# A change to a kernel

A Trainium2 kernel in raw Bass. Each change is traced through the code before it is run; then its result is given, and at the end why.

## The inputs

From the reference program:

~~~python
D_MODEL = 2048
BATCH = 1
SEQ = 512
DEPTH = 1
HEAD_DIM = 128
MOBA_HEADS = 8
MOBA_WIDTH = MOBA_HEADS * HEAD_DIM
MOBA_BLOCK = 256
MOBA_TOPK = 3
MOBA_QROWS = 128
ROPE_THETA = 500000.0
ROPE_DIM = HEAD_DIM // 4
DN_HEADS = 8
DN_KEY_DIM = 128
DN_VAL_DIM = 128
DN_QK_WIDTH = DN_HEADS * DN_KEY_DIM
DN_V_WIDTH = DN_HEADS * DN_VAL_DIM
DN_CONV_WIDTH = 4
DN_CHUNK = 64
MOE_GROUPS = 4
MOE_EXPERTS_PER_GROUP = 8
MOE_EXPERTS = MOE_GROUPS * MOE_EXPERTS_PER_GROUP
MOE_TOPK = 2
MOE_FF = 512
MOE_ROWS = 128
NORM_EPS = 1e-6
N_MOD = 6
IN_SPLITS = (MOBA_WIDTH, MOBA_WIDTH, MOBA_WIDTH, 2 * DN_QK_WIDTH + DN_V_WIDTH, DN_V_WIDTH,
             DN_HEADS, DN_HEADS, D_MODEL, D_MODEL)
IN_WIDTH = 3 * MOBA_WIDTH + 2 * DN_QK_WIDTH + 2 * DN_V_WIDTH + 2 * DN_HEADS + 2 * D_MODEL
kernel_name = "hybrid_moba_gdn_hmoe_block"
~~~

The reference program's inputs, by name, type and shape:

~~~text
x: float32 [1, 512, 2048]
c: float32 [1, 2048]
positions: int32 [1, 512]
w_ada: float32 [1, 2048, 12288]
b_ada: float32 [1, 12288]
norm_mix_pre: float32 [1, 2048]
norm_mix_post: float32 [1, 2048]
norm_ffn_pre: float32 [1, 2048]
norm_ffn_post: float32 [1, 2048]
w_in: float32 [1, 2048, 11280]
conv_w: float32 [1, 4, 3072]
dn_a_log: float32 [1, 8]
dn_dt_bias: float32 [1, 8]
dn_out_norm: float32 [1, 128]
w_branch_moba: float32 [1, 1024, 2048]
w_branch_delta: float32 [1, 1024, 2048]
w_out: float32 [1, 2048, 2048]
router_group_w: float32 [1, 2048, 4]
router_group_b: float32 [1, 4]
router_expert_w: float32 [1, 2048, 32]
router_expert_b: float32 [1, 32]
expert_w_gate: float32 [1, 32, 2048, 512]
expert_w_up: float32 [1, 32, 2048, 512]
expert_w_down: float32 [1, 32, 512, 2048]
~~~

## The kernel

This version passes the check below. Parts that the changes do not touch are left out, as marked.

~~~python
from contextlib import ExitStack, contextmanager
import numpy as np
import concourse.bass as bass
from concourse import mybir
F32 = mybir.dt.float32
F32R = mybir.dt.float32r
I32 = mybir.dt.int32
ALU = mybir.AluOpType
ACT = mybir.ActivationFunctionType
AX = mybir.AxisListType.X
P = 128
SEQ = 512
D = 2048
ND = D // P
NT = SEQ // P
HD = 128
HEADS = 8
WIDTH = HEADS * HD
ROPE = HD // 4
# ... lines 20 to 29 left out
COLS = 512
# ... lines 31 to 43 left out
(C_ID, C_ONES, C_CUM, C_TAIL, C_DEC, C_CAUSAL, C_RANK, C_ROT, C_LEV) = (0, 1, 2, 3, 4, 5, 6, 7, 8)
# ... lines 45 to 61 left out
    planes = np.ascontiguousarray(c.transpose(1, 0, 2))
# ... lines 63 to 71 left out
        self.eng, self.sem, self.base, self.off = eng, sem, 0, 0
    def do(self, ins):
        ins.then_inc(self.sem, 1)
        self.off += 1
        return ins
    def sync(self, but=0):
        self.eng.wait_ge(self.sem, self.base + (self.off - but))
    def link(self, ins):
        self.do(ins)
        self.sync()
    @contextmanager
    def loop(self, n, per):
        base, off = self.base, self.off
        with self.eng.Fori(0, n) as i:
            self.base, self.off = i * per + (base + off), 0
            yield i
            assert self.off == per, f"this loop signals {self.off} times a turn"
        self.base, self.off = base, off + n * per
class Carve:
    def __init__(self, *areas):
        self.areas = [[x, 0] for x in areas]
    def take(self, shape):
        n = int(np.prod(shape[1:]))
        for area in self.areas:
            x, at = area
            if at + n <= x.shape[1]:
                area[1] += n
                part = x[:, at:at + n]
                if len(shape) == 3:
                    part = part.rearrange("p (a b) -> p a b", a=shape[1])
                return part
        raise ValueError("the areas are full")
# ... lines 104 to 107 left out
        self.tb, self.sb, self.xb = banks
# ... lines 109 to 131 left out
def build(nc, a, out, dram):
    ctx = ExitStack()
    with ctx:
        starts = {}
        def sb(name, shape, dt=F32):
            starts[name] = -(-nc.sbuf_base // 32) * 32
            return ctx.enter_context(nc.sbuf_tensor(name, shape, dt))
        def rounded(name, shape):
            return nc.alloc_sbuf_tensor_at(name + "_r", shape, F32R, offset=starts[name])
        def sem(name):
            return ctx.enter_context(nc.semaphore(name))
        proj_t = dram("proj_t", [18, NT, P, SEQ])
        proj_n = dram("proj_n", [NT, P, 4 * COLS])
        mod_rows = dram("mod_rows", [16, COLS])
        T_QA, T_KA, T_DN, T_GA, T_GB = 0, 2, 4, 10, 14
        planes = sb("planes", [P, N_CONST, P])
        small = sb("small", [P, 64])
        half_pi = sb("half_pi", [P, 1])
        eps = sb("eps", [P, 1])
# ... lines 151 to 157 left out
        cos_t = sb("cos_t", [ROPE, SEQ])
        sin_t = sb("sin_t", [ROPE, SEQ])
        ba = sb("ba", [P, NT, 2 * HEADS])
        raw = [sb(f"raw{i}", [P, SLOT]) for i in range(4)]
# ... lines 162 to 166 left out
        area_1, area_2 = area[:, 0:ND, :], area[:, ND:2 * ND, :]
        stage = sb("stage", [P, 4, COLS])
        acc = sb("acc", [P, 2, COLS])
        x_all = sb("x_all", [P, NT, D])
# ... lines 171 to 182 left out
        ang_mem = sb("ang_mem", [P, SLOT])
# ... lines 184 to 186 left out
        ps = [ctx.enter_context(nc.psum_tensor(f"ps{i}", [P, 512], F32)) for i in range(8)]
        ident = planes[:, C_ID, :]
# ... lines 189 to 195 left out
        s_used = sem("s_used")
# ... lines 197 to 206 left out
        s_ev_a = sem("s_ev_a")
        s_ev_v = sem("s_ev_v")
# ... lines 209 to 215 left out
        s_dve = sem("s_dve")
        s_pool = sem("s_pool")
# ... lines 218 to 220 left out
        x_v = a["x"][0].rearrange("(t p) d -> p t d", p=P)
        yb_t = dram("yb_t", [HEADS, P, SEQ])
# ... lines 223 to 283 left out
        s_ot_out = sem("s_ot_out")
# ... lines 285 to 289 left out
        def column(x, h):
            return x[:, :, bass.ds(h, 1)].broadcast_to([P, NT, HD])
        def plane(c):
            return planes[:, c:c + 1, :].broadcast_to([P, NT, P])
        PARTS = [
            (IN_DN, T_DN, 4, False, 12), (IN_DN + 4 * COLS, T_DN + 4, 2, False, None),
            (IN_Z, 2, 2, True, None), (IN_VA, 0, 2, True, None),
# ... lines 297 to 312 stand in the diff
        s_at_in = [sem(f"s_at_in{i}") for i in range(2)]
        s_rot = sem("s_rot")
        s_roped = sem("s_roped")
        s_sc = sem("s_sc")
        s_nmax = sem("s_nmax")
        s_exp = sem("s_exp")
        s_prob = sem("s_prob")
        s_pt = sem("s_pt")
# ... lines 321 to 327 stand in the diff
        merged = x_all[:, :, :].rearrange("p m (k n) -> p (m k) n", n=SEQ)
        y_nat = x_all
        gate_in = sb("gate_in", [P, 4, SEQ])
        s_yl = sem("s_yl")
        s_yh = sem("s_yh")
        s_ysplit = sem("s_ysplit")
        s_gate = [sem(f"s_gate{i}") for i in range(2)]
        s_gsig = sem("s_gsig")
        s_merged = sem("s_merged")
        rows4 = dram("rows4", [4, D])
        x1_s = dram("x1_s", [SEQ, D])
        u2_s = dram("u2_s", [SEQ, D])
        yb_s = dram("yb_s", [2 * SEQ, D])
        NB = EXPERTS + MAX_OVER
        table = dram("table", [P * (NB + 1), 1], I32)
# ... lines 343 to 356 stand in the diff
        s_xin2 = sem("s_xin2")
        s_res = sem("s_res")
        s_rooty = sem("s_rooty")
        s_x1 = sem("s_x1")
        s_root1 = sem("s_root1")
        s_u2 = sem("s_u2")
        s_x1_out = sem("s_x1_out")
        s_u2_out = sem("s_u2_out")
        s_u2t = sem("s_u2t")
        s_u2t_out = sem("s_u2t_out")
# ... lines 367 to 369 left out
        s_table = sem("s_table")
# ... lines 371 to 377 left out
        both = rt.take([P, NT, EXPERTS])
# ... lines 379 to 391 left out
        fill = sb("fill", [P, NB + 1], I32)
# ... lines 393 to 396 left out
        NO_ROW = 1 << 20
# ... lines 398 to 453 left out
        def _(sp):
# ... lines 455 to 491 left out
            def merge_slot(c, s):
                sp.wait_ge(s_used, (c + N_IN) * 4 + (s + 1))
                sp.dma_start(raw[s][:, :].rearrange("p (t n) -> p t n", t=4),
                             (w_moba, w_delta)[s // 2][:, 4 * (s % 2):4 * (s % 2) + 4, bass.ds(c * COLS, COLS)]).then_inc(s_slot[s], 16)
            for s in range(4):
                merge_slot(0, s)
            for b in range(4):
                sp.wait_ge(s_stored[b], 16 * N_IN)
            sp.wait_ge(s_pool, 1)
            blocks = proj_t.rearrange("c b p n -> (c b) p n")[T_DN * 4:(T_DN + 6) * 4].rearrange("(j h) p n -> h p j n", j=3)
            with sp.Fori(0, HEADS // 2) as i:
                sp.wait_ge(s_silu, i * 6)
                for par in range(2):
                    sp.dma_start(dn_xin[par][:, :, PAD:PAD + SEQ],
                                 blocks[bass.ds(i * 2 + par, 1)].rearrange("a p j n -> (a p) j n")).then_inc(s_dn_in, 16)
                sp.wait_ge(s_on, i * 2)
                for par in range(2):
# ... lines 509 to 514 stand in the diff
                    sp.wait_ge(s_av, i * 2 + (par + 1))
# ... lines 516 to 524 stand in the diff
            with sp.Fori(0, 4) as c:
                for s in range(4):
                    sp.wait_ge(s_used, (c + (N_IN + 4)) * 4 + (s + 1))
                    sp.dma_start(raw[s][:, :].rearrange("p (t n) -> p t n", t=4),
                                 w_out[:, 4 * s:4 * s + 4, bass.ds(c * COLS, COLS)]).then_inc(s_slot[s], 16)
            sp.dma_start(w_r[:, :, 0:GROUPS], a["router_group_w"][0].rearrange("(t p) n -> p t n", p=P)).then_inc(s_rowb, 16)
# ... lines 531 to 544 stand in the diff
                    src = a[("expert_w_gate", "expert_w_up")[s // 4]][0, bass.ds(e, 1), (s % 4) * 4 * P:(s % 4 + 1) * 4 * P, :]
                    sp.dma_start(m_raw[s].rearrange("p (t n) -> p t n", t=4),
                                 src.rearrange("a (t p) n -> p (a t) n", p=P)).then_inc(s_mslot[s], 16)
                else:
# ... lines 549 to 556 stand in the diff
            with sp.Fori(1, EXPERTS) as j:
                for s in range(12):
# ... lines 559 to 561 left out
            with sp.If(n_blocks > EXPERTS):
                with sp.Fori(EXPERTS, n_blocks) as j:
# ... lines 564 to 580 left out
        def _(pool):
# ... lines 582 to 603 left out
            ins.then_inc(s_pool, 1)
            with pool.Fori(0, HEADS // 2) as i:
# ... lines 606 to 613 left out
                        pool.tensor_tensor(tiles(d.c_lev[n % 2]), tiles(d.n_t), plane(C_LEV + 1 + n), ALU.mult).then_inc(s_clev, 1)
                for par, d in enumerate(dn_heads):
# ... lines 616 to 631 stand in the diff
            pool.dma_start(br[:, :, :], a["b_ada"][0, 2 * D:6 * D].rearrange("(v t p) -> t v p", v=4, p=P)).then_inc(s_mr, 16)
            for n, g in enumerate(("norm_mix_post", "norm_ffn_pre", "norm_ffn_post")):
# ... lines 634 to 648 stand in the diff
                pool.indirect_dma_start(out=table, out_offset=bass.IndirectOffsetOnAxis(ap=place_i[:, n:n + 1], axis=0),
                                        in_=id_i[:, n:n + 1], in_offset=None,
                                        bounds_check=P * (NB + 1) - 1, oob_is_err=False).then_inc(s_table, 16)
# ... lines 652 to 658 stand in the diff
            pool.wait_ge(s_route_v, 6)
            n_blocks = pool.value_load(plan[0:1, MAX_OVER:MAX_OVER + 1], min_val=EXPERTS, max_val=NB)
            def gather(j, n):
                pool.tensor_copy(g_idx[:, :], tok_i[:, bass.ds(j, 1)]).then_inc(s_gi, 1)
                pool.wait_ge(s_gi, n)
                pool.nop(nofuse=True)
# ... lines 665 to 690 left out
        def _(pe):
# ... lines 692 to 696 left out
            def mod_columns(c, n, par):
                pe.wait_ge(s_acc, n)
                for j in range(4):
                    mm = pe.matmul(ps[6][:, bass.ds(c * 4 + j, 1)], acc[:, par, j * P:(j + 1) * P],
# ... lines 701 to 706 left out
            for t in range(ND):
                if t >= 4:
                    pe.wait_ge(s_uhi, t - 3)
                for m in range(NT):
                    tr = pe.transpose(ps[t % 4][:, m * P:(m + 1) * P], x_all[:, m, t * P:(t + 1) * P], ident)
# ... lines 712 to 714 left out
            for m in range(NT):
                tok = slice(m * P, (m + 1) * P)
                for t in range(ND):
                    mm = split3(pe, ps[5][:, m * 16:(m + 1) * 16], u_hi[:, t, tok], u_lo[:, t, tok],
# ... lines 719 to 723 left out
            for col0, row0, n, natural, ada0 in PARTS:
                with pe.Fori(0, n) as c:
                    for s in range(4):
                        pe.wait_ge(s_lo, (c + done) * 4 + (s + 1))
                        for b in range(4):
                            if s == 0:
                                pe.wait_ge((s_ev_a, s_ev_v)[b // 2], (c + done) * 2 + (b % 2 + 1))
                            for t in range(4):
                                cols = slice(t * COLS, (t + 1) * COLS)
                                part = slice(t * COLS + b * P, t * COLS + (b + 1) * P)
                                w_lo = raw_r[s]
                                k = 4 * s + t
                                first, last = k == 0, k == ND - 1
                                if natural:
                                    tok = slice(b * P, (b + 1) * P)
                                    mm = split3(pe, ps[b][:, :], u_hi[:, k, tok], u_lo[:, k, tok],
# ... lines 740 to 803 left out
            def dn_level(i, n):
# ... lines 805 to 812 left out
                for par, d in enumerate(dn_heads):
# ... lines 814 to 816 left out
                    mm = per_tile(d.tb, d.x_sb, d.inv_t)
                    if n < NL - 1:
                        mm = per_tile(d.sb, d.inv_t, d.x_sb)
# ... lines 820 to 852 left out
            pe.wait_ge(s_ev_a, 2 * N_IN + 2)
            pe.wait_ge(s_ev_v, 2 * N_IN + 2)
            with pe.Fori(0, HEADS // 2) as i:
# ... lines 856 to 862 left out
                for c in range(NC):
                    if c:
                        dn_scan_w(i, c)
# ... lines 866 to 899 stand in the diff
                        for t in range(4):
                            part = slice(t * COLS + b * P, t * COLS + (b + 1) * P)
                            k = (s % 2) * 4 + t
                            y = (s // 2) * HEADS + k
                            mm = split3(pe, ps[b + 4 * (s // 2)][:, :], hi[s % 2][:, part], raw_r[s][:, part],
                                        yh[:, y, :], yl[:, y, :], k == 0, k == HEADS - 1)
# ... lines 906 to 912 stand in the diff
                    pe.wait_ge(s_lo, (c + (N_IN + 4)) * 4 + (s + 1))
                    for b in range(4):
                        if s == 0:
                            pe.wait_ge((s_ev_a, s_ev_v)[b // 2], (c + N_IN) * 2 + (b % 2 + 1))
                        tok = slice(b * P, (b + 1) * P)
                        for t in range(4):
                            cols = slice(t * COLS, (t + 1) * COLS)
                            k = 4 * s + t
                            mm = split3(pe, ps[b][:, :], yh[:, k, tok], yl[:, k, tok],
                                        hi[s % 2][:, cols], raw_r[s][:, cols], k == 0, k == ND - 1)
                        if s == 3 and b < 3:
# ... lines 924 to 941 stand in the diff
            mm.then_inc(s_logit, 1)
            pe.wait_ge(s_route_v, 3)
            for m in range(NT):
                for k in range(m):
                    pe.matmul(ps[5][:, m * EXPERTS:(m + 1) * EXPERTS], ones, both[:, k, :], start=k == 0, stop=False)
                pe.matmul(ps[5][:, m * EXPERTS:(m + 1) * EXPERTS], planes[:, C_RANK, :], both[:, m, :], start=m == 0, stop=True)
            for m in range(NT):
                mm = pe.matmul(ps[6][:, 0:EXPERTS], ones, both[:, m, :], start=m == 0, stop=m == NT - 1)
            mm.then_inc(s_route_pe, 1)
            pe.wait_ge(s_route_v, 4)
            pe.transpose(ps[7][0:EXPERTS, 0:P], cnt[:, 1, :], ident).then_inc(s_route_pe, 1)
# ... lines 953 to 955 left out
            def block_transposes(n):
                for q in range(4):
                    if q >= 2:
                        pe.wait_ge(s_xelo, n + (q - 1))
                    for t in range(4):
                        tr = pe.transpose(ps[2 + q % 2][:, t * P:(t + 1) * P], xg[:, (4 * q + t) * P:(4 * q + t + 1) * P], ident)
# ... lines 962 to 966 left out
            with pe.Fori(0, n_blocks) as j:
                for s in range(8):
# ... lines 969 to 972 left out
                    for t in range(4):
                        cols = slice(t * COLS, (t + 1) * COLS)
                        k = 4 * (s % 4) + t
                        mm = split3(pe, ps[s // 4][:, :], xe_hi[:, k, :], xe_lo[:, k, :],
# ... lines 977 to 981 left out
                for t in range(NF):
                    tr = pe.transpose(ps[0][:, t * P:(t + 1) * P], h_e[:, t * P:(t + 1) * P], ident)
                tr.then_inc(s_ht, 1)
                pe.wait_ge(s_htlo, j + 1)
                for s in range(8, 12):
                    pe.wait_ge(s_mlo, j * 12 + (s + 1))
                    for b in range(4):
# ... lines 989 to 991 left out
                        mm = split3(pe, ps[4 + b][:, :], ht_hi[:, s - 8, :], ht_lo[:, s - 8, :],
# ... lines 993 to 997 left out
        def _(act):
# ... lines 999 to 1020 left out
            for t in range(ND):
# ... lines 1022 to 1026 left out
                act.activation(u_hi[:, t, :], ps[t % 4][:, :], ACT.Identity, scale=a_col[:, 0, t:t + 1],
                               bias=mod_col[:, t:t + 1]).then_inc(s_uhi, 1)
# ... lines 1029 to 1063 left out
            with act.Fori(0, HEADS // 2) as i:
# ... lines 1065 to 1092 left out
                for par, d in enumerate(dn_heads):
                    act.wait_ge(s_uw, count(i, 1, 0, par))
                    act.copy(d.u_sol, d.tb[:, :]).then_inc(s_u, 1)
# ... lines 1096 to 1098 left out
                for par, d in enumerate(dn_heads):
                    act.wait_ge(s_sd, count(i, NC, NC - 1, par))
                    act.activation(d.n_t, d.tb[:, :], ACT.Square).then_inc(s_osq, 1)
                for par, d in enumerate(dn_heads):
                    act.wait_ge(s_oms, count(i, 1, 0, par))
                    act.activation(d.o_ms, d.o_ms, ACT.Sqrt, scale=1.0 / HD, bias=eps[:, :]).then_inc(s_oroot, 1)
                for par, d in enumerate(dn_heads):
                    act.wait_ge(s_ot, count(i, 1, 0, par))
# ... lines 1107 to 1128 stand in the diff
                    act_split(s % 4, (c + (N_ADA1 + N_IN + s // 4)) * 16 + 16, (c + N_IN) * 4 + (s + 3))
                    if s <= 2:
                        sigmoid_row(c, s - 1)
                for b in (2, 3):
                    sigmoid_row(c, b)
            act.wait_ge(s_used, 4 + 4 * (N_IN + 4))
            act.wait_ge(s_merged, 4 + 16)
            for q in range(4):
                act.copy(yh[:, 4 * q:4 * q + 4, :], merged[:, 4 * q:4 * q + 4, :]).then_inc(s_yh, 1)
            def project_out(c, last):
                for s in range(1, 4 if last else 5):
                    act_split(s % 4, (c + (N_ADA1 + N_IN + 4 + s // 4)) * 16 + 16, (c + (N_IN + 4)) * 4 + (s + 3))
# ... lines 1141 to 1162 stand in the diff
            act.activation(r1[:, 4, :], r1[:, 4, :], ACT.Exp).then_inc(s_route_a, 1)
            def expert_hi(j, x):
                act.wait_ge(s_mslot[x % 12], j * 16 + (mslot_base[x % 12] + 16 * (x // 12) + 16))
                act.wait_ge(s_mused, j * 12 + (x + 9))
                act.copy(m_hi[x % 4], m_raw[x % 12]).then_inc(s_mhi, 1)
            def rows_hi(n):
# ... lines 1169 to 1175 stand in the diff
            n_blocks = act.value_load(plan[0:1, MAX_OVER:MAX_OVER + 1], min_val=EXPERTS, max_val=NB)
            rows_hi(0)
            with act.Fori(0, n_blocks) as j:
# ... lines 1179 to 1186 left out
                act.copy(ht_hi.rearrange("p a b -> p (a b)"), ps[0][:, :]).then_inc(s_hthi, 1)
# ... lines 1188 to 1198 left out
        def _(dve):
# ... lines 1200 to 1218 left out
            def accumulate(ring, s, par, slot_done, used):
                for t in range(4):
# ... lines 1221 to 1224 left out
                    else:
                        ins = dve.scalar_tensor_tensor(acc[:, par, :], w, cond[:, k:k + 1], acc[:, par, :], ALU.mult, ALU.add)
# ... lines 1227 to 1291 left out
            with ch.loop(HEADS // 2, 54) as i:
                dve.wait_ge(s_dn_in, i * 32 + 32)
                for j in (1, 0, 2):
                    for k in range(CONV):
                        for par, d in enumerate(dn_heads):
# ... lines 1297 to 1300 left out
                            else:
                                ch.sync(but=0 if par and k == CONV - 1 else 1)
                                ins = dve.scalar_tensor_tensor(d.cv[:, j, :], src, w, d.cv[:, j, :], ALU.mult, ALU.add)
# ... lines 1304 to 1326 left out
                for par, d in enumerate(dn_heads):
                    dve.wait_ge(s_eg, count(i, 1, 0, par))
                    for t in range(NT):
                        c = slice(t * P, (t + 1) * P)
                        ins = dve.scalar_tensor_tensor(d.dec[:, c], d.xb[:, c], gcum[:, t, bass.ds(i * 2 + par, 1)], planes[:, C_DEC, :],
# ... lines 1332 to 1359 left out
                for n in range(NL):
                    for par, d in enumerate(dn_heads):
                        dve.wait_ge(s_corr, count(i, NL, n, par))
                        dve.wait_ge(s_inv if n else s_first, count(i, NL if n else 1, n - 1 if n else 0, par))
                        ins = dve.tensor_tensor(d.inv_t, d.inv_t, d.tb[:, :], ALU.subtract)
                        if n < NL - 1:
                            ch.do(ins)
                            ins = dve.tensor_tensor(d.inv, d.inv, d.sb[:, :], ALU.subtract)
# ... lines 1368 to 1394 left out
                for par, d in enumerate(dn_heads):
                    dve.wait_ge(s_osq, count(i, 1, 0, par))
                    dve.tensor_reduce(d.o_ms, tiles(d.n_t), AX, ALU.add).then_inc(s_oms, 1)
                for par, d in enumerate(dn_heads):
                    dve.wait_ge(s_oroot, count(i, 1, 0, par))
                    ch.do(dve.reciprocal(d.o_ms, d.o_ms))
                for par, d in enumerate(dn_heads):
                    ch.sync(but=1)
                    ch.do(dve.tensor_tensor(tiles(d.o_out), tiles(d.tb[:, :]), d.o_ms.rearrange("p (t a) -> p t a", a=1).broadcast_to([P, NT, HD]), ALU.mult))
# ... lines 1404 to 1433 stand in the diff
            with ch.loop(4, 8) as c:
                for s in range(4):
                    dve_split((s + 1) % 4, (c + N_IN) * 4 + (s + 2))
                for b in range(4):
                    g = gate_in[:, (b % 2) * 2, :], gate_in[:, (b % 2) * 2 + 1, :]
                    dve.wait_ge(s_gsig, c * 4 + (b + 1))
                    if b < 3:
                        dve.wait_ge(s_bank, (c + N_IN) * 3 + (b + 1))
                    else:
                        dve.wait_ge(s_used, (c + N_IN) * 4 + 8)
                    ch.do(dve.tensor_tensor(g[0], g[0], ps[b][:, :], ALU.mult))
                    ch.link(dve.tensor_tensor(g[1], g[1], ps[4 + b][:, :], ALU.mult))
# ... lines 1446 to 1452 stand in the diff
                for s in range(3 if last else 4):
                    dve_split((s + 1) % 4, (c + (N_IN + 4)) * 4 + (s + 2))
                for b in range(2, 4):
                    if b == 2:
                        dve.wait_ge(s_bank, (c + (N_IN + 4)) * 3 + 3)
                    else:
                        dve.wait_ge(s_used, (c + (N_IN + 4)) * 4 + 8)
                    dve.tensor_copy(y_nat[:, b, bass.ds(c * COLS, COLS)], ps[b][:, :]).then_inc(s_ev_v, 1)
# ... lines 1461 to 1484 stand in the diff
                return small[:, 0:n].rearrange("p (a e) -> p a e", a=1).broadcast_to([P, NT, n])
            def first_of_max(x, best, one_hot, scratch, index, n):
                ch.link(dve.tensor_reduce(best, x, AX, ALU.max))
# ... lines 1488 to 1524 left out
            for q in (2, 3):
                ch.link(dve.tensor_scalar(cnt[:, 2, :], cnt[:, 0, :], float(q * ROWS), None, ALU.is_gt))
                ins = dve.tensor_tensor(cnt[:, 1, :], cnt[:, 1, :], cnt[:, 2, :], ALU.add)
# ... lines 1528 to 1617 left out
    planes, small = shape_constants()
# ... lines 1619 to 1624 left out
    def dram(name, shape, dt=F32):
        return nc.dram_tensor(f"{name}_dram", shape, dt).ap()
# ... lines 1627 to 1629 left out
~~~

## The check

Each version is built for the chip and then run in the instruction-level simulator with its race detector on. The run must end, and the outputs must be finite and agree with the reference within bounds. A version can fail by a data race, a semaphore race, a deadlock, NaN or inf, wrong values, a read of memory that it has not written, or a refusal by the build. The simulator fills memory that was never written with NaN and refuses most reads of bytes that still belong to an earlier tile.

## Change 1, to the kernel above

~~~diff
--- before.py
+++ after.py
@@ -297,16 +297,16 @@
             (IN_QA, T_QA, 4, False, 16), (IN_GA, T_GA, 4, False, 8), (IN_GB, T_GB, 4, False, 20),
         ]
         N_ADA1 = 8
-        ya_t = dram("ya_t", [HEADS, P, SEQ])
         SCALE = HD ** -0.5
-        at = Carve(area_1.rearrange("p a b -> p (a b)"), area_2.rearrange("p a b -> p (a b)"))
+        at = Carve(x_all[:, :, :].rearrange("p a b -> p (a b)"))
         at_q = [at.take([P, SEQ]) for _ in range(2)]
         at_k = [at.take([P, SEQ]) for _ in range(2)]
         at_v = [at.take([P, NT, HD]) for _ in range(2)]
         rot = at.take([P, SEQ])
         prob = at.take([P, NT, SEQ])
         prob_t = at.take([P, NT, SEQ])
-        at_o = at.take([P, SEQ])
+        at_scores = [ps[1][:, 2 * P:3 * P], ps[1][:, 0:2 * P], ps[2][:, 0:3 * P], ps[3][:, 0:4 * P]]
+        at_turned = [ps[4][:, 0:4 * P], ps[5][:, P:4 * P], ps[6][:, 0:2 * P], ps[5][:, 0:P]]
         at_raw = sb("at_raw", [P, NT])
         at_max = sb("at_max", [P, NT])
         at_sum = sb("at_sum", [P, NT])
@@ -321,7 +321,7 @@
         s_pt_out = sem("s_pt_out")
         s_av = sem("s_av")
         s_av_out = sem("s_av_out")
-        s_ya = sem("s_ya")
+        s_av_lo = sem("s_av_lo")
         N_IN = sum(p[2] for p in PARTS)
         yh = u_hi[:, :, :]
         yl = u_lo[:, :, :]
@@ -343,14 +343,18 @@
         mr = sb("mr", [ND, 4, P])
         br = sb("br", [ND, 4, P])
         gr = sb("gr", [ND, 3, P])
-        ra = Carve(area_2.rearrange("p a b -> p (a b)"))
-        row_g1, row_a2, row_s2 = ra.take([P, D]), ra.take([P, D]), ra.take([P, D])
-        x_in = ra.take([P, D])
+        row_g1 = gate_in[:, :, :].rearrange("p a b -> p (a b)")
+        row_a2 = ang_mem[:, :]
+        row_s2 = stage[:, :, :].rearrange("p a b -> p (a b)")
+        u2_nat = area_2.rearrange("p (m k) n -> p m (k n)", m=NT)
         u2_t = area_1
         w_r = sb("w_r", [P, ND, GROUPS + EXPERTS])
         NR = GROUPS + EXPERTS
         b_r = sb("b_r", [P, NR])
         ss2 = sb("ss2", [P, 2, NT])
+        ss_y = sb("ss_y", [P, NT, 4])
+        s_ysq = sem("s_ysq")
+        s_ysum = sem("s_ysum")
         s_mr = sem("s_mr")
         s_rows4 = sem("s_rows4")
         s_rowb = sem("s_rowb")
@@ -509,6 +513,7 @@
                     sp.dma_start(dn_z[par], proj_n[:, :, bass.ds((i * 2 + par) * HD + WIDTH, HD)].rearrange("b p n -> p b n")).then_inc(s_dn_z, 16)
             sp.wait_ge(s_ot_out, HEADS)
             sp.wait_ge(s_yb, 16 * HEADS)
+            sp.dma_start(area_2[:, HEADS:2 * HEADS, :], yb_t.rearrange("h p n -> p h n")).then_inc(s_yl, 16)
             tq = proj_t.rearrange("c b p n -> (c b) p n")
             with sp.Fori(0, HEADS // 2) as i:
                 for par in range(2):
@@ -516,9 +521,6 @@
                     for dst, first in ((at_q[par], T_QA * 4), (at_k[par], T_KA * 4)):
                         sp.dma_start(dst, tq[bass.ds(i * 2 + (par + first), 1)].rearrange("a p n -> (a p) n")).then_inc(s_at_in[par], 16)
                     sp.dma_start(at_v[par], proj_n[:, :, bass.ds((i * 2 + par) * HD, HD)].rearrange("b p n -> p b n")).then_inc(s_at_in[par], 16)
-            sp.wait_ge(s_ya, 16 * HEADS)
-            sp.dma_start(area_2[:, 0:HEADS, :], ya_t.rearrange("h p n -> p h n")).then_inc(s_yl, 16)
-            sp.dma_start(area_2[:, HEADS:2 * HEADS, :], yb_t.rearrange("h p n -> p h n")).then_inc(s_yl, 16)
             with sp.Fori(1, 4) as c:
                 for s in range(4):
                     merge_slot(c, s)
@@ -531,14 +533,13 @@
             sp.dma_start(w_r[:, :, GROUPS:NR], a["router_expert_w"][0].rearrange("(t p) n -> p t n", p=P)).then_inc(s_rowb, 16)
             sp.dma_start(b_r[:, 0:GROUPS], a["router_group_b"].broadcast_to([P, GROUPS])).then_inc(s_rowb, 16)
             sp.dma_start(b_r[:, GROUPS:NR], a["router_expert_b"].broadcast_to([P, EXPERTS])).then_inc(s_rowb, 16)
-            sp.wait_ge(s_used, 4 + 4 * (N_IN + 8))
             sp.wait_ge(s_rows4, 16)
+            sp.wait_ge(s_merged, 4 + 16)
             for n, dst in enumerate((row_g1, row_s2, row_a2)):
                 sp.dma_start(dst, rows4[n:n + 1, :].broadcast_to([P, D])).then_inc(s_rowb, 16)
             for m in range(NT):
-                if m:
-                    sp.wait_ge(s_x1, m)
-                sp.dma_start(x_in, x_v[:, m, :]).then_inc(s_xin2, 16)
+                sp.wait_ge(s_used, 4 * (N_IN + 7) + (m + 5))
+                sp.dma_start(raw[m][:, :], x_v[:, m, :]).then_inc(s_xin2, 16)
             def expert_slot(e, j, s):
                 sp.wait_ge(s_mused, j * 12 + (s + 1))
                 if s < 8:
@@ -549,8 +550,9 @@
                     src = a["expert_w_down"][0, bass.ds(e, 1), (s - 8) * P:(s - 7) * P, :]
                     sp.dma_start(m_raw[s], src.rearrange("a p n -> (a p) n")).then_inc(s_mslot[s], 16)
             for s in range(4):
+                sp.wait_ge(s_x1, s + 1)
                 expert_slot(0, 0, s)
-            sp.wait_ge(s_u2, NT)
+            sp.wait_ge(s_u2_out, 16 * NT)
             sp.wait_ge(s_logit, 1)
             for s in range(4, 12):
                 expert_slot(0, 0, s)
@@ -616,16 +618,6 @@
                     pool.wait_ge(s_ot_out, count(i, 1, 0, par))
                     pool.dma_start(yb_t[bass.ds(i * 2 + par, 1)].rearrange("a p n -> (a p) n"), d.o_out).then_inc(s_yb, 16)
             pool.wait_ge(s_yb, 16 * HEADS)
-            with pool.Fori(0, HEADS) as h:
-                pool.wait_ge(s_av_out, h + 1)
-                pool.dma_start(ya_t[bass.ds(h, 1)].rearrange("a p n -> (a p) n"), at_o).then_inc(s_ya, 16)
-            tg = proj_t.rearrange("c b p n -> (c b) p n")
-            with pool.Fori(0, 4) as c:
-                for b in range(4):
-                    pool.wait_ge(s_merged, c * 4 + (b + 3))
-                    for k, first in enumerate((T_GA * 4, T_GB * 4)):
-                        pool.dma_start(gate_in[:, (b % 2) * 2 + k, :],
-                                       tg[bass.ds(c * 4 + (b + first), 1)].rearrange("a p n -> (a p) n")).then_inc(s_gate[b % 2], 16)
             pool.wait_ge(s_row_out, 16 * 16)
             flat = mod_rows.rearrange("c n -> (c n)")
             pool.dma_start(mr[:, :, :], flat.rearrange("(v t p) -> t v p", v=4, p=P)).then_inc(s_mr, 16)
@@ -634,15 +626,22 @@
                 pool.dma_start(gr[:, n, :], a[g][0].rearrange("(t p) -> t p", p=P)).then_inc(s_mr, 16)
             pool.wait_ge(s_res, 1)
             pool.dma_start(rows4.rearrange("v (t p) -> t v p", p=P), mr[:, :, :]).then_inc(s_rows4, 16)
+            tg = proj_t.rearrange("c b p n -> (c b) p n")
+            with pool.Fori(0, 4) as c:
+                for b in range(4):
+                    pool.wait_ge(s_merged, c * 4 + (b + 3))
+                    for k, first in enumerate((T_GA * 4, T_GB * 4)):
+                        pool.dma_start(gate_in[:, (b % 2) * 2 + k, :],
+                                       tg[bass.ds(c * 4 + (b + first), 1)].rearrange("a p n -> (a p) n")).then_inc(s_gate[b % 2], 16)
+            pool.memset(fill[:, :], NO_ROW).then_inc(s_pool, 1)
+            pool.wait_ge(s_pool, 2)
+            pool.dma_start(table.rearrange("(p b) a -> p (b a)", p=P), fill[:, :]).then_inc(s_table, 16)
             for m in range(NT):
                 pool.wait_ge(s_x1, m + 1)
                 pool.dma_start(x1_s[m * P:(m + 1) * P, :], y_nat[:, m, :]).then_inc(s_x1_out, 16)
             for m in range(NT):
                 pool.wait_ge(s_u2, m + 1)
-                pool.dma_start(u2_s[m * P:(m + 1) * P, :], y_nat[:, m, :]).then_inc(s_u2_out, 16)
-            pool.memset(fill[:, :], NO_ROW).then_inc(s_pool, 1)
-            pool.wait_ge(s_pool, 2)
-            pool.dma_start(table.rearrange("(p b) a -> p (b a)", p=P), fill[:, :]).then_inc(s_table, 16)
+                pool.dma_start(u2_s[m * P:(m + 1) * P, :], u2_nat[:, m, :]).then_inc(s_u2_out, 16)
             pool.wait_ge(s_table, 16)
             pool.wait_ge(s_route_v, 8)
             for n in range(2 * NT):
@@ -652,7 +651,7 @@
             pool.wait_ge(s_table, 16 + 16 * 2 * NT)
             pool.dma_start(row_i[:, :], table.rearrange("(p b) a -> p (b a)", p=P)).then_inc(s_table, 16)
             pool.wait_ge(s_u2_out, 16 * NT)
-            pool.wait_ge(s_u2t, ND)
+            pool.wait_ge(s_x1_out, 16 * NT)
             pool.memset(xg, 0.0).then_inc(s_pool, 1)
             pool.wait_ge(s_pool, 3)
             pool.wait_ge(s_route_v, 9)
@@ -866,34 +865,45 @@
                     dn_scan_o(i, c)
                 dn_out(i)
             pe.sem_inc(s_av, 2)
-            with pe.Fori(0, HEADS // 2) as i:
+            def at_rotate(par, loaded):
+                pe.wait_ge(s_at_in[par], loaded)
+                pe.nop(nofuse=True)
+                for bank, x in ((ps[0], at_q[par]), (ps[7], at_k[par])):
+                    pe.matmul(bank[0:ROPE, :], planes[0:ROPE, C_ROT, 0:ROPE], x[0:ROPE, :], start=True, stop=True).then_inc(s_rot, 1)
+            def at_head(i, par, last):
+                h = i * 2 + par
+                pe.wait_ge(s_roped, h * 2 + 2)
+                for m in range(NT):
+                    pe.matmul(at_scores[m], at_q[par][:, m * P:(m + 1) * P], at_k[par][:, 0:(m + 1) * P],
+                              start=True, stop=True).then_inc(s_sc, 1)
+                if not last:
+                    at_rotate(1 - par, (i + par) * 48 + 48)
+                pe.wait_ge(s_av_out, h)
+                pe.wait_ge(s_av_lo, h)
+                for m in range(NT):
+                    pe.wait_ge(s_prob, h * NT + (m + 1))
+                    for k in range(m + 1):
+                        tr = pe.transpose(at_turned[k][:, (m - k) * P:(m - k + 1) * P], prob[:, m, k * P:(k + 1) * P], ident)
+                tr.then_inc(s_pt, 1)
+                for k in range(NT):
+                    pe.wait_ge(s_pt_out, h * NT + (k + 1))
+                    mm = pe.matmul(ps[4][:, k * P:SEQ], at_v[par][:, k, :], prob_t[:, k, k * P:SEQ],
+                                   start=k == 0, stop=k == NT - 1)
+                mm.then_inc(s_av, 1)
+            pe.wait_ge(s_ot_out, HEADS)
+            at_rotate(0, 48)
+            with pe.Fori(0, HEADS // 2 - 1) as i:
                 for par in range(2):
-                    h = i * 2 + par
-                    pe.wait_ge(s_at_in[par], i * 48 + 48)
-                    pe.wait_ge(s_pt_out, h * NT)
-                    pe.nop(nofuse=True)
-                    pe.matmul(ps[4][0:ROPE, :], planes[0:ROPE, C_ROT, 0:ROPE], at_q[par][0:ROPE, :], start=True, stop=True).then_inc(s_rot, 1)
-                    pe.matmul(ps[5][0:ROPE, :], planes[0:ROPE, C_ROT, 0:ROPE], at_k[par][0:ROPE, :], start=True, stop=True).then_inc(s_rot, 1)
-                    pe.wait_ge(s_roped, h * 2 + 2)
-                    pe.wait_ge(s_av_out, h)
-                    for m in range(NT):
-                        pe.matmul(ps[m][:, 0:(m + 1) * P], at_q[par][:, m * P:(m + 1) * P], at_k[par][:, 0:(m + 1) * P],
-                                  start=True, stop=True).then_inc(s_sc, 1)
-                    for m in range(NT):
-                        pe.wait_ge(s_prob, h * NT + (m + 1))
-                        for k in range(m + 1):
-                            tr = pe.transpose(ps[4 + k][:, m * P:(m + 1) * P], prob[:, m, k * P:(k + 1) * P], ident)
-                    tr.then_inc(s_pt, 1)
-                    for k in range(NT):
-                        pe.wait_ge(s_pt_out, h * NT + (k + 1))
-                        mm = pe.matmul(ps[0][:, k * P:SEQ], at_v[par][:, k, :], prob_t[:, k, k * P:SEQ],
-                                       start=k == 0, stop=k == NT - 1)
-                    mm.then_inc(s_av, 1)
-            pe.wait_ge(s_ysplit, 4)
+                    at_head(i, par, False)
+            for par in range(2):
+                at_head(HEADS // 2 - 1, par, par == 1)
             pe.wait_ge(s_av_out, HEADS)
+            pe.wait_ge(s_av_lo, HEADS)
             with pe.Fori(0, 4) as c:
                 for s in range(4):
                     pe.wait_ge(s_lo, (c + N_IN) * 4 + (s + 1))
+                    if s == 2:
+                        pe.wait_ge(s_ysplit, 2)
                     for b in range(4):
                         if s == 0:
                             pe.wait_ge(s_merged, c * 4 + (b + 1))
@@ -906,7 +916,7 @@
                         if s == 3 and b < 3:
                             mm.then_inc(s_bank, 1)
                     mm.then_inc(s_used, 1)
-            pe.wait_ge(s_ysplit, 8)
+            pe.wait_ge(s_ysplit, 6)
             pe.wait_ge(s_merged, 4 + 16)
             with pe.Fori(0, 4) as c:
                 for s in range(4):
@@ -924,18 +934,18 @@
                             mm.then_inc(s_bank, 1)
                     mm.then_inc(s_used, 1)
             pe.sem_inc(s_mused, 12)
-            pe.wait_ge(s_u2, NT)
             pe.wait_ge(s_ev_a, 2 + 2 * (N_IN + 4))
             pe.wait_ge(s_ev_v, 2 + 2 * (N_IN + 4))
-            for t in range(ND):
-                if t >= 4:
-                    pe.wait_ge(s_u2t_out, t - 3)
-                for m in range(NT):
-                    tr = pe.transpose(ps[t % 4][:, m * P:(m + 1) * P], y_nat[:, m, t * P:(t + 1) * P], ident)
-                tr.then_inc(s_u2t, 1)
-            pe.wait_ge(s_u2t_out, ND)
             pe.wait_ge(s_rowb, 16 * 7)
             for m in range(NT):
+                pe.wait_ge(s_u2, m + 1)
+                for q in range(4):
+                    if m:
+                        pe.wait_ge(s_u2t_out, 4 * m + q - 3)
+                    for t in range(4):
+                        tr = pe.transpose(ps[q][:, t * P:(t + 1) * P], u2_nat[:, m, (4 * q + t) * P:(4 * q + t + 1) * P], ident)
+                    tr.then_inc(s_u2t, 1)
+                pe.wait_ge(s_u2t_out, 4 * m + 4)
                 for t in range(ND):
                     mm = pe.matmul(ps[4][:, m * NR:(m + 1) * NR], u2_t[:, t, m * P:(m + 1) * P], w_r[:, t, :],
                                    start=t == 0, stop=t == ND - 1)
@@ -1107,22 +1117,22 @@
                     act.copy(d.o_out, d.xb[:, :]).then_inc(s_ot_out, 1)
             with act.Fori(0, HEADS) as h:
                 for m in range(NT):
-                    act.wait_ge(s_nmax, h * NT + (m + 1))
+                    act.wait_ge(s_nmax, h * NT + max(m, 1) + 1)
                     act.wait_ge(s_pt, h)
-                    act.activation(prob[:, m, 0:(m + 1) * P], ps[m][:, 0:(m + 1) * P], ACT.Exp, scale=SCALE,
+                    act.activation(prob[:, m, 0:(m + 1) * P], at_scores[m], ACT.Exp, scale=SCALE,
                                    bias=at_max[:, m:m + 1], accum_out=at_sum[:, m:m + 1]).then_inc(s_exp, 1)
                 act.wait_ge(s_pt, h + 1)
+                act.wait_ge(s_av, h + 2)
                 for k in range(NT):
-                    act.copy(prob_t[:, k, k * P:SEQ], ps[4 + k][:, k * P:SEQ]).then_inc(s_pt_out, 1)
+                    act.copy(prob_t[:, k, k * P:SEQ], at_turned[k]).then_inc(s_pt_out, 1)
                 act.wait_ge(s_av, h + 3)
-                act.wait_ge(s_ya, h * 16)
-                act.copy(at_o, ps[0][:, :]).then_inc(s_av_out, 1)
+                act.copy(yh[:, bass.ds(h, 1), :].rearrange("p a n -> p (a n)"), ps[4][:, :]).then_inc(s_av_out, 1)
             def sigmoid_row(c, b):
                 act.wait_ge(s_gate[b % 2], (c * 2 + b // 2) * 32 + 32)
                 g = gate_in[:, (b % 2) * 2:(b % 2) * 2 + 2, :]
                 act.activation(g, g, ACT.Sigmoid).then_inc(s_gsig, 1)
-            act.wait_ge(s_yl, 32)
-            for q in range(4):
+            act.wait_ge(s_yl, 16)
+            for q in range(2, 4):
                 act.copy(yh[:, 4 * q:4 * q + 4, :], area_2[:, 4 * q:4 * q + 4, :]).then_inc(s_yh, 1)
             with act.Fori(0, 4) as c:
                 for s in range(1, 5):
@@ -1141,22 +1151,31 @@
                 for b in range(2):
                     act.wait_ge(s_bank, (c + (N_IN + 4)) * 3 + (b + 1))
                     act.copy(y_nat[:, b, bass.ds(c * COLS, COLS)], ps[b][:, :]).then_inc(s_ev_a, 1)
-            with act.Fori(0, 3) as c:
+            def square_out(c):
+                act.wait_ge(s_ev_a, c * 2 + (2 * N_IN + 4))
+                act.wait_ge(s_ev_v, c * 2 + (2 * N_IN + 4))
+                for b in range(NT):
+                    ch.link(act.activation(acc[:, 0, :], y_nat[:, b, bass.ds(c * COLS, COLS)], ACT.Square,
+                                           accum_out=ss_y[:, b, bass.ds(c, 1)]))
+            with ch.loop(3, NT) as c:
                 project_out(c, False)
+                square_out(c)
             project_out(3, True)
-            act.wait_ge(s_ev_a, 2 + 2 * (N_IN + 4))
-            act.wait_ge(s_ev_v, 2 + 2 * (N_IN + 4))
-            junk = stage[:, :, :].rearrange("p a b -> p (a b)")
+            square_out(3)
+            act.sem_inc(s_ysq, 1)
+            act.wait_ge(s_ysum, 1)
+            act.activation(ss2[:, 0, :], ss2[:, 0, :], ACT.Sqrt, scale=1.0 / D, bias=eps[:, :]).then_inc(s_rooty, 1)
+            def root_x1(m):
+                act.wait_ge(s_x1, m + 1)
+                ch.link(act.activation(u2_nat[:, m, :], y_nat[:, m, :], ACT.Square, accum_out=ss2[:, 1, m:m + 1]))
+                act.activation(ss2[:, 1, m:m + 1], ss2[:, 1, m:m + 1], ACT.Sqrt, scale=1.0 / D, bias=eps[:, :]).then_inc(s_root1, 1)
+            root_x1(0)
             for m in range(NT):
-                ch.link(act.activation(junk, y_nat[:, m, :], ACT.Square, accum_out=ss2[:, 0, m:m + 1]))
-            act.activation(ss2[:, 0, :], ss2[:, 0, :], ACT.Sqrt, scale=1.0 / D, bias=eps[:, :]).then_inc(s_rooty, 1)
-            for m in range(NT):
-                act.wait_ge(s_x1, m + 1)
-                ch.link(act.activation(junk, y_nat[:, m, :], ACT.Square, accum_out=ss2[:, 1, m:m + 1]))
-            act.activation(ss2[:, 1, :], ss2[:, 1, :], ACT.Sqrt, scale=1.0 / D, bias=eps[:, :]).then_inc(s_root1, 1)
-            for t in range(ND):
-                act.wait_ge(s_u2t, t + 1)
-                act.copy(u2_t[:, t, :], ps[t % 4][:, :]).then_inc(s_u2t_out, 1)
+                if m + 1 < NT:
+                    root_x1(m + 1)
+                for q in range(4):
+                    act.wait_ge(s_u2t, 4 * m + q + 1)
+                    act.copy(u2_t[:, 4 * q:4 * q + 4, m * P:(m + 1) * P], ps[q][:, :].rearrange("p (a n) -> p a n", a=4)).then_inc(s_u2t_out, 1)
             act.wait_ge(s_route_v, 1)
             act.activation(tmp4, tmp4, ACT.Exp).then_inc(s_route_a, 1)
             act.wait_ge(s_route_v, 2)
@@ -1169,7 +1188,7 @@
                 for q in range(4):
                     act.wait_ge(s_xt, n + (q + 1))
                     act.copy(xe_hi[:, 4 * q:4 * q + 4, :].rearrange("p a b -> p (a b)"), ps[2 + q % 2][:, :]).then_inc(s_xehi, 1)
-            act.wait_ge(s_ysplit, 8)
+            act.wait_ge(s_ysplit, 6)
             for x in range(3):
                 expert_hi(0, x)
             act.wait_ge(s_route_v, 6)
@@ -1404,30 +1423,51 @@
                 for par, d in enumerate(dn_heads):
                     ch.sync(but=1 - par)
                     dve.tensor_tensor(tiles(d.o_out), tiles(d.o_out), d.z_sig, ALU.mult).then_inc(s_on, 1)
-            with ch.loop(HEADS // 2, 2 * 16) as i:
+            def at_rope(par, h):
+                for n, (bank, x) in enumerate(((ps[0], at_q[par]), (ps[7], at_k[par]))):
+                    dve.wait_ge(s_rot, h * 2 + (n + 1))
+                    ch.link(dve.tensor_tensor(rot[0:ROPE, :], bank[0:ROPE, :], sin_t[:, :], ALU.mult))
+                    if n == 0:
+                        dve.wait_ge(s_rot, h * 2 + 2)
+                    ch.link(dve.tensor_tensor(x[0:ROPE, :], x[0:ROPE, :], cos_t[:, :], ALU.mult))
+                    dve.tensor_tensor(x[0:ROPE, :], x[0:ROPE, :], rot[0:ROPE, :], ALU.add).then_inc(s_roped, 1)
+                    dve.wait_ge(s_roped, h * 2 + (n + 1))
+            def at_softmax(h):
+                for m in range(NT):
+                    dve.wait_ge(s_sc, h * NT + (m + 1))
+                    diag = at_scores[m][:, m * P:(m + 1) * P]
+                    ch.link(dve.tensor_tensor(diag, diag, planes[:, C_CAUSAL, :], ALU.add))
+                    ch.link(dve.reduce_max(at_raw[:, m:m + 1], at_scores[m], AX))
+                    dve.tensor_scalar(at_max[:, m:m + 1], at_raw[:, m:m + 1], -SCALE, None, ALU.mult).then_inc(s_nmax, 1)
+                for m in range(NT):
+                    dve.wait_ge(s_exp, h * NT + (m + 1))
+                    ch.link(dve.reciprocal(at_sum[:, m:m + 1], at_sum[:, m:m + 1]))
+                    dve.tensor_scalar(prob[:, m, 0:(m + 1) * P], prob[:, m, 0:(m + 1) * P], at_sum[:, m:m + 1], None,
+                                      ALU.mult).then_inc(s_prob, 1)
+            def at_low(h):
+                dve.wait_ge(s_av_out, h + 1)
+                part = yl[:, bass.ds(h, 1), :].rearrange("p a n -> p (a n)")
+                high = yh[:, bass.ds(h, 1), :].rearrange("p a n -> p (a n)").bitcast(F32)
+                dve.tensor_tensor(part, ps[4][:, :], high, ALU.subtract).then_inc(s_av_lo, 1)
+            at_rope(0, 0)
+            with ch.loop(HEADS // 2 - 1, 2 * 16) as i:
                 for par in range(2):
                     h = i * 2 + par
-                    for n, x in enumerate((at_q[par], at_k[par])):
-                        dve.wait_ge(s_rot, h * 2 + (n + 1))
-                        ch.link(dve.tensor_tensor(rot[0:ROPE, :], ps[4 + n][0:ROPE, :], sin_t[:, :], ALU.mult))
-                        if n == 0:
-                            dve.wait_ge(s_rot, h * 2 + 2)
-                        ch.link(dve.tensor_tensor(x[0:ROPE, :], x[0:ROPE, :], cos_t[:, :], ALU.mult))
-                        dve.tensor_tensor(x[0:ROPE, :], x[0:ROPE, :], rot[0:ROPE, :], ALU.add).then_inc(s_roped, 1)
-                        dve.wait_ge(s_roped, h * 2 + (n + 1))
-                    for m in range(NT):
-                        dve.wait_ge(s_sc, h * NT + (m + 1))
-                        diag = ps[m][:, m * P:(m + 1) * P]
-                        ch.link(dve.tensor_tensor(diag, diag, planes[:, C_CAUSAL, :], ALU.add))
-                        ch.link(dve.reduce_max(at_raw[:, m:m + 1], ps[m][:, 0:(m + 1) * P], AX))
-                        dve.tensor_scalar(at_max[:, m:m + 1], at_raw[:, m:m + 1], -SCALE, None, ALU.mult).then_inc(s_nmax, 1)
-                    for m in range(NT):
-                        dve.wait_ge(s_exp, h * NT + (m + 1))
-                        ch.link(dve.reciprocal(at_sum[:, m:m + 1], at_sum[:, m:m + 1]))
-                        dve.tensor_scalar(prob[:, m, 0:(m + 1) * P], prob[:, m, 0:(m + 1) * P], at_sum[:, m:m + 1], None,
-                                          ALU.mult).then_inc(s_prob, 1)
-            for q in range(4):
-                dve.wait_ge(s_yh, q + 1)
+                    at_softmax(h)
+                    at_rope(1 - par, h + 1)
+                    at_low(h)
+            for h in range(HEADS - 2, HEADS):
+                at_softmax(h)
+                if h == HEADS - 2:
+                    at_rope(1, h + 1)
+                at_low(h)
+            dve.wait_ge(s_mr, 16 * 5)
+            ch.link(dve.tensor_tensor(mr[:, :, :], mr[:, :, :], br[:, :, :], ALU.add))
+            ch.do(dve.tensor_tensor(mr[:, 0, :], mr[:, 0, :], gr[:, 0, :], ALU.mult))
+            ch.do(dve.scalar_tensor_tensor(mr[:, 2, :], mr[:, 2, :], 1.0, gr[:, 1, :], ALU.add, ALU.mult))
+            dve.tensor_tensor(mr[:, 3, :], mr[:, 3, :], gr[:, 2, :], ALU.mult).then_inc(s_res, 1)
+            for q in range(2, 4):
+                dve.wait_ge(s_yh, q - 1)
                 dve.tensor_tensor(yl[:, 4 * q:4 * q + 4, :], area_2[:, 4 * q:4 * q + 4, :],
                                   yh[:, 4 * q:4 * q + 4, :].bitcast(F32), ALU.subtract).then_inc(s_ysplit, 1)
             dve.sem_inc(s_merged, 4)
@@ -1446,7 +1486,7 @@
                     dve.tensor_tensor(merged[:, bass.ds(c * 4 + b, 1), :].rearrange("p a n -> p (a n)"), g[0], g[1],
                                       ALU.add).then_inc(s_merged, 1)
             for q in range(4):
-                dve.wait_ge(s_yh, q + 5)
+                dve.wait_ge(s_yh, q + 3)
                 dve.tensor_tensor(yl[:, 4 * q:4 * q + 4, :], merged[:, 4 * q:4 * q + 4, :],
                                   yh[:, 4 * q:4 * q + 4, :].bitcast(F32), ALU.subtract).then_inc(s_ysplit, 1)
             def project_out(c, last):
@@ -1461,24 +1501,25 @@
             with dve.Fori(0, 3) as c:
                 project_out(c, False)
             project_out(3, True)
-            dve.wait_ge(s_mr, 16 * 5)
-            ch.link(dve.tensor_tensor(mr[:, :, :], mr[:, :, :], br[:, :, :], ALU.add))
-            ch.do(dve.tensor_tensor(mr[:, 0, :], mr[:, 0, :], gr[:, 0, :], ALU.mult))
-            ch.do(dve.scalar_tensor_tensor(mr[:, 2, :], mr[:, 2, :], 1.0, gr[:, 1, :], ALU.add, ALU.mult))
-            dve.tensor_tensor(mr[:, 3, :], mr[:, 3, :], gr[:, 2, :], ALU.mult).then_inc(s_res, 1)
+            dve.wait_ge(s_ysq, 1)
+            dve.tensor_reduce(ss2[:, 0, :], ss_y[:, :, :], AX, ALU.add).then_inc(s_ysum, 1)
             dve.wait_ge(s_rooty, 1)
             ch.link(dve.reciprocal(ss2[:, 0, :], ss2[:, 0, :]))
             dve.wait_ge(s_rowb, 16 * 7)
+            dve.wait_ge(s_xin2, 16 * NT)
+            def first_residual(m):
+                ch.link(dve.scalar_tensor_tensor(y_nat[:, m, :], y_nat[:, m, :], ss2[:, 0, m:m + 1], row_g1, ALU.mult, ALU.mult))
+                dve.tensor_tensor(y_nat[:, m, :], y_nat[:, m, :], raw[m][:, :], ALU.add).then_inc(s_x1, 1)
+            def second_input(m):
+                dve.wait_ge(s_root1, m + 1)
+                ch.link(dve.reciprocal(ss2[:, 1, m:m + 1], ss2[:, 1, m:m + 1]))
+                ch.link(dve.scalar_tensor_tensor(u2_nat[:, m, :], y_nat[:, m, :], ss2[:, 1, m:m + 1], row_a2, ALU.mult, ALU.mult))
+                dve.tensor_tensor(u2_nat[:, m, :], u2_nat[:, m, :], row_s2, ALU.add).then_inc(s_u2, 1)
+            first_residual(0)
             for m in range(NT):
-                ch.link(dve.scalar_tensor_tensor(y_nat[:, m, :], y_nat[:, m, :], ss2[:, 0, m:m + 1], row_g1, ALU.mult, ALU.mult))
-                dve.wait_ge(s_xin2, (m + 1) * 16)
-                dve.tensor_tensor(y_nat[:, m, :], y_nat[:, m, :], x_in, ALU.add).then_inc(s_x1, 1)
-            dve.wait_ge(s_root1, 1)
-            ch.link(dve.reciprocal(ss2[:, 1, :], ss2[:, 1, :]))
-            for m in range(NT):
-                dve.wait_ge(s_x1_out, 16 * NT)
-                ch.link(dve.scalar_tensor_tensor(y_nat[:, m, :], y_nat[:, m, :], ss2[:, 1, m:m + 1], row_a2, ALU.mult, ALU.mult))
-                dve.tensor_tensor(y_nat[:, m, :], y_nat[:, m, :], row_s2, ALU.add).then_inc(s_u2, 1)
+                if m + 1 < NT:
+                    first_residual(m + 1)
+                second_input(m)
             def over_tiles(x, n):
                 return x.rearrange("p (t a) -> p t a", a=1).broadcast_to([P, NT, n])
             def numbers(n):
~~~

### Trace

1. Hunks in order.
- Attention buffers move from `area_1`/`area_2` to `x_all`; `ya_t` and `at_o` go; `at_scores` uses banks 1, 1, 2, 3; `at_turned` uses 4, 5, 6, 5.
- `s_ya` becomes `s_av_lo`.
- `row_g1`, `row_a2`, `row_s2` become `gate_in`, `ang_mem`, `stage`; `u2_nat` is `area_2`; `ss_y`, `s_ysq`, `s_ysum` are new.
- SP: `yb_t` loads earlier, the `ya_t` load goes, x goes into `raw[m]`, expert slots get new waits.
- Pool: `ya_t` stores go, gate loads move behind `s_res`, table fill moves earlier, u2 stores read `u2_nat`, `xg` waits `s_x1_out`.
- PE: `at_rotate`/`at_head` pipeline (banks 0 and 7 for rotation, 4 for the output), new `s_ysplit` counts, u2 transposes per row tile.
- ACT: exp from `at_scores`, output into `yh`, squares per column block, `root_x1`.
- DVE: `at_rope`, `at_softmax`, `at_low`, earlier `mr` work, interleaved residual.

2. Carve size: q, k, v take 6 × 512 = 3072 elements, `rot` 512, `prob` and `prob_t` 2048 each: 7680 of the 4 × 2048 = 8192 in `x_all`. It fits. New SBUF is `ss_y`, 64 bytes per partition, so no sum is needed.

3. Input loading. SP waits `s_av >= i*2 + (par+1)`, with `pe.sem_inc(s_av, 2)` as start. For i=0 it needs 1 and 2; for i=1, par=0 it needs 3, the end of head 0. `at_rotate(1 - par, (i + par) * 48 + 48)`: head 0 asks parity 1 for 48, head 1 asks parity 0 for 96, head 6 (i=3, par=0) asks parity 1 for 192. Head h+1's load needs head h-1's output matmul only, which PE has already issued. No cycle; the full counts are awaited.

4. DVE loop count: `at_rope` signals 4 links, `at_softmax` 8 + 4 = 12, `at_low` none on `ch`. Two heads give 32 = `2 * 16`. Closed.

5. Turned banks. PE transposes all, `s_pt` rises, ACT copies `at_turned[k]`. After k=0 is copied, `s_pt_out` lets PE write `ps[4]` while ACT reads bank 5: different banks. The k=1 and k=3 copies share bank 5, but PE finished both before `s_pt`. `act.wait_ge(s_av, h + 2)` protects `prob_t` from the previous head. Next head's transposes wait `s_av_out` and `s_av_lo` at h, so ACT's and DVE's reads of `ps[4]` are over. `at_low` waits for `s_av_out`, so ACT and DVE do not meet in bank 4.

6. Score banks, head 0. PE issues
`pe.matmul(at_scores[m], ...).then_inc(s_sc, 1)` for m = 0, 1, 2, 3 with no wait between. m=0 writes `ps[1][:, 2*P:3*P]`; m=1 writes `ps[1][:, 0:2*P]`: the same 2 KiB bank, all 128 partitions.
DVE runs `dve.wait_ge(s_sc, h * NT + (m + 1))`, so for m=0 it waits for 1 only. It then runs `tensor_tensor(diag, diag, ...)`, which reads and writes `ps[1][:, 256:384]`, and `reduce_max` on the same columns.
Is DVE's access ordered against PE's m=1 matmul? That matmul signals `s_sc` = 2, which DVE does not await until its m=1 turn. PE does not wait for DVE between m=0 and m=1. Nothing orders them: PE streams 256 columns into bank 1 just when DVE is released onto bank 1.
The Trainium skill's PSUM page says that two engines on one bank and 32-partition quadrant at once raise a collision, also at disjoint columns, and that the guard must go by bank and quadrant rather than by address.

7. Does something else close step 6? On the ACT side, `act.wait_ge(s_nmax, h * NT + max(m, 1) + 1)` makes the exp of m=0 wait until DVE has finished m=1, so ACT against DVE in bank 1 is ordered. That wait does nothing for PE against DVE. `s_roped` precedes all four matmuls, so it does not separate m=0 from m=1 either. For later heads (h=1 needs `s_sc` 5, h=7 needs 29) the same pair recurs. Before the change each `ps[m]` was its own bank, so the same count was enough. The suspicion stands. The accumulate bits are harmless: `start=True` for m=1 clears bits, not the data of m=0.

8. Rotation banks. `at_rotate` writes 0 and 7; DVE reads bank 0 after `s_rot` 1 while PE may write bank 7. Distinct banks. The next rotation starts after `s_roped` covers the previous reads. Closed.

9. `yh`/`yl`. Rows 0 to 7 come from ACT and DVE under `s_av_out`/`s_av_lo`, which PE awaits at HEADS; rows 8 to 15 under `s_ysplit` 2, awaited at s=2, where `y` starts at 8. Later counts: `s_yh` reaches 2 then 6, DVE waits 3 to 6; `s_ysplit` reaches 6. Consistent.

10. Pool order. `s_mr` gets 5 DMAs, DVE sets `s_res`, then later `sem_inc(s_merged, 4)`; Pool issues rows4 and then gates. DVE does not wait for a gate before `s_res`, so no cycle. The producers of `s_row_out` are left out.

11. Row buffers. SP waits `s_merged` 20 before overwriting `gate_in`, so its last reads are done. Other uses of `ang_mem` and `stage` at that time are in left-out lines. `raw[m]` waits `4*(N_IN+7)+(m+5)`, which is 4 + 4(N_IN+7) + m + 1, the end of the slot's last use. The expert load over `raw[s]` waits `s_x1` s+1, after DVE read it.

12. Squares. `square_out(c)` waits 2·N_IN + 4 + 2c on both evacuation counters: after c=3 that is 2·N_IN + 10, equal to `2 + 2*(N_IN+4)`. Four links per turn match `ch.loop(3, NT)`. `s_ysq` follows the last link, so `ss_y` is written before the DVE sum.

13. u2. ACT's square scratch in `u2_nat[:, m]` is linked before `s_root1`, and DVE overwrites after `s_root1` m+1. PE waits `s_u2` m+1; for m≥1 each `ps[q]` waits `s_u2t_out` 4m+q-3, the copy of that bank one tile earlier. Closed.

14. Weighing. Every count and buffer move traced closes except step 6. There, PE's write of `ps[1]` for m=1 and DVE's read and write of `ps[1]` for m=0 are unordered, in the first attention head and in each later one. The bytes are disjoint, so the fault shows only if the bank is what is judged, and the check names a bank conflict as a data race. Forecast: it fails with a PSUM bank conflict between PE and DVE on bank 1.

Verdict before the run: it fails with a data race (chance of passing: 25 in 100).

### Result

The version failed with a data race.

~~~text
PsumBankConflict: PSUM bank conflict (core 0): DVE READ(ps1) and the earlier PE WRITE(ps1) both use PSUM bank 1, partitions 0-31, and nothing orders them: the earlier instruction is PE instruction #5567 and engine DVE is only synchronized with PE instructions through #5566.
Prior Instruction I-4098 :  PE Matmult out=[dt.float32@ps1_set:[[512, 128], [1, 256]]] in=[dt.float32@x_all_set+1024:[[8192, 128], [1, 256]], dt.float32@x_all_set+128:[[8192, 128], [1, 128]]] start_tensor_calc=True stop_tensor_calc=True tile_size=(128, 128) tile_position=(0, 0)  update:S[s_sc]++1
Current Instruction I-7846 : DVE TensorTensor wait:S[s_sc]>=R[DVE_tmp_7843] out=[dt.float32@ps1_set+256:[[512, 128], [1, 128]]] in=[dt.float32@ps1_set+256:[[512, 128], [1, 128]], dt.float32@planes_set+640:[[1792, 128], [1, 128]]] op=AluOpType.add  update:S[s_dve]++1
~~~

## Trying a fix

Step 6 found this fault: PE #5567, the Matmult on columns 0 to 255 of `ps1`, is m=1, and DVE knows PE only through #5566, which is m=0. DVE's m=0 turn has to wait for the second `s_sc` increment, as ACT's already does on `s_nmax`.

~~~diff
--- before.py
+++ after.py
@@ -1435,5 +1435,5 @@
             def at_softmax(h):
                 for m in range(NT):
-                    dve.wait_ge(s_sc, h * NT + (m + 1))
+                    dve.wait_ge(s_sc, h * NT + max(m, 1) + 1)
                     diag = at_scores[m][:, m * P:(m + 1) * P]
                     ch.link(dve.tensor_tensor(diag, diag, planes[:, C_CAUSAL, :], ALU.add))
~~~

For m=0 DVE now waits for `h * NT + 2`, so both matmuls into bank 1 have ended; m=2 and m=3 keep their own banks. PE issues the four score matmuls without waiting for DVE between them, so no cycle arises, and no count changes. The next head's scores follow `s_roped`, which comes after `s_exp`. The risk left is a second fault in the reused `ang_mem`, `stage` or `x_all`, whose other uses are partly left out. Chance of passing: 77 in 100.

The patched version passed the check.

The run confirms that raising one `s_sc` threshold for m=0 removes the reported conflict and leaves no other that the check finds; the patched version was not run on a chip. The patch cures the fault and keeps the bank packing and the rest of the change. It gives up letting DVE's m=0 work start beside PE's m=1 matmul. The forecast's doubt about `ang_mem`, `stage` and `x_all` rested partly on left-out lines.

## Why change 1 failed

The deciding rule is the Trainium skill's PSUM page: two engines must be kept apart by bank and quadrant, not by address. Before the change each m had its own `ps[m]`, so a wait for its own score matmul was enough. A run of the failing version on the chip can come out wrong: the page reports error 1004, wrong reads and mostly dropped writes when such accesses overlap, even at disjoint columns.

The trace in hindsight. Step 6 decided it. Step 7 rightly saw that ACT's `max(m, 1)` orders ACT against DVE but not PE against DVE; its counts recompute as 4 + 1 = 5 and 28 + 1 = 29. The result settles step 14's doubt whether the bank is what is judged. One clause of step 14 is false: the check as printed lists a data race but does not name a bank conflict, and only the result shows that a conflict counts as one. Step 10 left the producers of `s_row_out` open, and step 11 left other uses of `ang_mem` and `stage` open, both on left-out lines. The patched version differs from the failing one in a single wait, so neither held a fault that the check finds. The trace named no second fault.

To carry over. When tiles that had a PSUM bank each are packed into one bank, recheck every per-tile wait. Any two accesses by different engines to the same bank and 32-partition quadrant, reads included, must be ordered one way or the other, even where their columns are disjoint.
